# A change to a kernel

A Trainium2 kernel in Tile. Each change is traced through the code before it is run; then its result is given, and at the end why.

## The inputs

From the reference program:

~~~python
D_MODEL = 1024
BATCH = 1
SEQ = 2048
DEPTH = 1
DEC_BATCH = 8
DEC_SEQ = 8
PAST_LEN = 8192
PAGE_SIZE = 128
HEAD_DIM = 64
SWA_KV_HEADS = 2
SWA_GROUP = 3
SWA_WINDOW = 128
DIL_HEADS = 6
DIL_PATTERNS = ((128, 1), (512, 4), (2048, 16))
DIL_MAX_WINDOW = 2048
MEM_HEADS = 4
MEM_TOKENS = 256
BLK = 128
ROPE_THETA = 10000.0
EPS = 1e-6
SCALE = HEAD_DIM ** -0.5
Q_A = SWA_KV_HEADS * SWA_GROUP * HEAD_DIM
KV_A = SWA_KV_HEADS * HEAD_DIM
Q_B = DIL_HEADS * HEAD_DIM
KV_B = DIL_HEADS * HEAD_DIM
Q_X = MEM_HEADS * HEAD_DIM
IN_SIZES = (Q_A, KV_A, KV_A, Q_B, KV_B, KV_B, Q_X)
IN_WIDTH = Q_A + 2 * KV_A + Q_B + 2 * KV_B + Q_X
MIX_WIDTH = Q_A + Q_B + Q_X
D_FF = ((8 * D_MODEL + 3 * 256 - 1) // (3 * 256)) * 256
kernel_name = "hymba_swa_sink_dilated_memxattn_decoder_step"
_drawn_inputs = setup_inputs
def setup_inputs(seed: int = 0) -> dict:
    key = jax.random.key(seed)
    ks = jax.random.split(key, 24)
    f32 = jnp.float32
    lb_a = min(SWA_WINDOW, PAST_LEN)
    lb_b = min(DIL_MAX_WINDOW, PAST_LEN)
    def nrm(k, shape, scale=1.0):
        return scale * jax.random.normal(k, shape, f32)
    def gain(k):
        return 1.0 + 0.02 * jax.random.normal(k, (DEPTH, D_MODEL), f32)
    return {
        "x_prompt": nrm(ks[0], (BATCH, SEQ, D_MODEL)),
        "x_sample": nrm(ks[1], (DEC_BATCH, DEC_SEQ, D_MODEL)),
        "cache_swa_k": nrm(ks[2], (DEPTH, DEC_BATCH, lb_a, SWA_KV_HEADS, HEAD_DIM)),
        "cache_swa_v": nrm(ks[3], (DEPTH, DEC_BATCH, lb_a, SWA_KV_HEADS, HEAD_DIM)),
        "cache_dil_k": nrm(ks[4], (DEPTH, DEC_BATCH, lb_b, DIL_HEADS, HEAD_DIM)),
        "cache_dil_v": nrm(ks[5], (DEPTH, DEC_BATCH, lb_b, DIL_HEADS, HEAD_DIM)),
        "cache_mem_k": nrm(ks[6], (DEPTH, DEC_BATCH, MEM_TOKENS, MEM_HEADS, HEAD_DIM)),
        "cache_mem_v": nrm(ks[7], (DEPTH, DEC_BATCH, MEM_TOKENS, MEM_HEADS, HEAD_DIM)),
        "mem_prompt": nrm(ks[8], (BATCH, MEM_TOKENS, D_MODEL)),
        "g_pre_mix": gain(ks[9]),
        "w_in": nrm(ks[10], (DEPTH, D_MODEL, IN_WIDTH), D_MODEL ** -0.5),
        "sinks": nrm(ks[11], (DEPTH, SWA_KV_HEADS, SWA_GROUP)),
        "w_mem_kv": nrm(ks[12], (DEPTH, D_MODEL, 2 * MEM_HEADS * HEAD_DIM), D_MODEL ** -0.5),
        "w_o": nrm(ks[13], (DEPTH, MIX_WIDTH, D_MODEL), MIX_WIDTH ** -0.5),
        "g_post_mix": gain(ks[14]),
        "g_pre_ffn": gain(ks[15]),
        "w_gate": nrm(ks[16], (DEPTH, D_MODEL, D_FF), D_MODEL ** -0.5),
        "w_up": nrm(ks[17], (DEPTH, D_MODEL, D_FF), D_MODEL ** -0.5),
        "w_down": nrm(ks[18], (DEPTH, D_FF, D_MODEL), D_FF ** -0.5),
        "g_post_ffn": gain(ks[19]),
    }
def setup_inputs(seed=0):
    import zlib
    import numpy as np
    out = dict(_drawn_inputs(seed))
    spreads = {}
    factors = {'sinks': 6.486, 'g_post_mix': 3.463, 'g_pre_ffn': 3.414, 'g_post_ffn': 4.909}
    for name, (base, spread) in spreads.items():
        noise = np.random.default_rng([zlib.crc32(name.encode()), seed]).standard_normal(out[name].shape)
        drawn = base * np.exp(spread * noise) if base else spread * noise
        out[name] = __import__('jax').numpy.asarray(drawn.astype(out[name].dtype))
    for name, factor in factors.items():
        out[name] = (out[name] * factor).astype(out[name].dtype)
    return out
~~~

## The kernel

This version passes the check below. Parts that the changes do not touch are left out, as marked.

~~~python
import heapq
from contextlib import ExitStack
import numpy as np
import concourse.bass as bass
import concourse.tile as tile
from concourse import mybir
from concourse._compat import with_exitstack
from concourse.masks import make_identity
F32 = mybir.dt.float32
F32R = mybir.dt.float32r
BF16 = mybir.dt.bfloat16
AF = mybir.ActivationFunctionType
# ... lines 13 to 25 left out
PAT = (1, 4, 16)
# ... lines 27 to 70 left out
def body(ctx, tc, a, o, upto=9, dbg=None):
# ... lines 72 to 277 left out
    def group1(t, g):
# ... lines 279 to 297 left out
        if g < 2:
            zr = s1.tile([128, 384], F32, name="zr", bufs=2)
            s_ = rotary(s1, z, zr[:m].rearrange("p (h d e) -> p h d e", d=1, e=64), t, 6, m)
            for i, f in enumerate(s_):
# ... lines 302 to 374 left out
    def x_blocks(t):
# ... lines 376 to 383 left out
        def blk(h):
# ... lines 385 to 395 left out
            return dict(nk=256, oview=ident_view, q=qt[:, h, :], k1=KKx[:, h, :], k2=KLx[:, h, :],
# ... lines 397 to 519 left out
    PZ = dict(ps=ps1, z=ps1, nz=3, nT=2)
    Aq = []
    def a_dense(t, g, ZT):
# ... lines 523 to 529 left out
        if g == 0:
            ZT[t] = s2a.tile([128, 8, 2, 64], F32, name="za")
            for i, f in enumerate(rotary(s2a, z[:m, :320], ZT[t][:m, 0:5], t, 5, m)):
# ... lines 533 to 541 left out
        for i, f in enumerate(rotary(s2a, z[:m, :192], za[:m, 5:8], t, 3, m)):
# ... lines 543 to 588 left out
    def a_blocks(t, qa):
# ... lines 590 to 592 left out
        def blk(h):
# ... lines 594 to 614 left out
            return dict(nk=nk, oview=lambda x: x.rearrange("p (u j) -> p u j", j=128), q=qa[:, h, :],
# ... lines 616 to 640 left out
                nc.tensor.transpose(pt[:, j, :], nat[:, 4 * (i % 2) + j].rearrange("p d e -> p (d e)"), idn)
            if what == "q":
                sl.defer_t(stack_q(pt, st["Q"][:, s4]))
            else:
                sl.defer_t([lambda: nc.scalar.activation(st["K"][:, s4], pt, AF.Copy),
                            lambda: nc.vector.tensor_sub(st["L"][:, s4], pt, st["K"][:, s4].bitcast(F32))])
            if n == 1:
                load("q", 1)
        def loads():
            load("k", 0)
            load("k", 1)
            load("q", 0)
        return [loads] + [lambda n=n: run(n) for n in range(8)]
    def load_V(p, r):
        c = slice(p * 128, p * 128 + 128)
        dst = VB[r][:, :, 1:129]
        if r == 16:
            nc.sync.dma_start(dst, pdv.rearrange("(j c) e -> j c e", c=16)[:, :, c])
            return
        if r == 4:
            v = pdv.rearrange("(b j a c) e -> c b a j e", b=4, j=32, a=4, c=4)
        else:
            v = pdv.rearrange("(b j c) e -> b c j e", b=16, j=8, c=16)[None]
        for i in range(16):
            nc.sync.dma_start(dst[:, i, :], v[i // v.shape[1], i % v.shape[1], :, :, c])
    bn = [0]
    def b_blocks(h):
        st = BH[h]
        even = h % 2 == 0
        Q = st["Q"].rearrange("p t j -> p (t j)")
        os_ = {}
        def blk(pi, r, i):
            c, b = (i, 0) if r == 16 else divmod(i, 4) if r == 4 else (0, i)
            mc = 384 + 256 * pi
            s0 = c + r * 128 * b
            qs = slice(s0, s0 + r * 127 + 1, r)
            def keys(K):
                if r == 16:
                    return K[:, c, :]
                n = 32 if r == 4 else 8
                v = K.rearrange("p (a c) j -> p a c j", c=4)[:, :, c, :] if r == 4 else K
                if b == 0:
                    return v[:, :, 0:n]
                return v[:, :, n * (b - 1):n * (b + 1)].rearrange("p a (u j) -> p u a j", u=2)
            def oview(x):
                if r == 16:
                    return x
                n = 32 if r == 4 else 8
                if b == 0:
                    return x.rearrange("p (a j) -> p a j", j=n)
                return x.rearrange("p (u a j) -> p u a j", u=2, j=n)
            nk = 128 if b == 0 else 256
            mask = masks[:, 128:256] if r == 16 else masks[:, mc + 256 - nk:mc + 256]
            vs = [i] if nk == 128 else [i - 1, i]
            e = i % 8
            if e == 0:
                os_["t"] = s2.tile([128, 8, 66], F32, name="OS", bufs=3)
            OS = os_["t"]
            n = bn[0]
            bn[0] += 1
            def store():
                u = i // 8
                if r == 16:
                    dst = obs[pi].rearrange("(i c) h e -> i c h e", c=16)[:, 8 * u:8 * u + 8, h, :]
                    nc.sync.dma_start(dst, OS)
                elif r == 4:
                    dst = obs[pi].rearrange("(b i c) h e -> i c b h e", b=4, c=4)[:, 2 * u:2 * u + 2, :, h, :]
                    for q in range(2):
                        nc.sync.dma_start(dst[:, q], OS[:, 4 * q:4 * q + 4])
                else:
                    dst = obs[pi].rearrange("(b i) h e -> i b h e", i=128)[:, 8 * u:8 * u + 8, h, :]
                    nc.sync.dma_start(dst, OS)
            def post():
                if n % 4 == 3:
                    nc.scalar.activation(OS[:, e - 3:e + 1, 0:65], OB[:, :, 0:65], AF.Copy)
                if e == 7:
                    sl.defer(1, store)
                if i == 15 and h in (1, 3):
                    load_V(h // 2 + 1, r)
            return dict(nk=nk, oview=oview, q=Q[:, qs], k1=keys(st["K"]), k2=keys(st["L"]),
# ... lines 721 to 727 stand in the diff
    def bcast(pool, name, src, m=128):
        g = pool.tile([128, D], F32, name=name, bufs=1)
        nc.sync.dma_start(g[:m], bass.AP(tensor=src.tensor, offset=src.offset, ap=[[0, m], [1, D]]))
        return g
    CT, BST, CTT, X3, HN = {}, {}, {}, {}, {}
    def load_a(t):
        c, r0 = R["s"].tile([128, 512], F32, name="ca", bufs=3), t * 128
        CT[t, 0] = c
        nc.sync.dma_start(c[:, :384], cat[r0:r0 + 128, 0:384])
        nc.sync.dma_start(c[:, 384:], cat[r0:r0 + 128, 768:896])
    def load_b(t):
        r0 = t * 128
        b = BST[t] = R["s"].tile([128, 3, 6, 66], F32, name="bst", bufs=2)
        nc.sync.dma_start(b.rearrange("p a h e -> p a (h e)"), obs[:, r0:r0 + 128].rearrange("a p h e -> p a (h e)"))
        c = CT[t, 1] = R["s"].tile([128, 512], F32, name="cb", bufs=2)
        nc.sync.dma_start(c[:, :128], cat[r0:r0 + 128, 896:])
    def load_x3(t):
        X3[t] = R["n"].tile([128, D], F32, name="x3")
        nc.sync.dma_start(X3[t], xrows(t))
    def combine(t):
        b, ct = BST.pop(t), CT[t, 1]
        nt = R["s"].tile([128, 6], F32, name="c_nt", bufs=2)
        w = R["s"].tile([128, 3, 6], F32, name="c_w", bufs=2)
        l = R["s"].tile([128, 3, 6], F32, name="c_l", bufs=2)
        den = R["s"].tile([128, 6], F32, name="c_d", bufs=2)
        nm = b[:, :, :, 65]
        def s0():
            nc.vector.tensor_tensor(nt, nm[:, 0], nm[:, 1], op=OP.min)
            nc.vector.tensor_tensor(nt, nt, nm[:, 2], op=OP.min)
            nc.vector.tensor_sub(w, nt[:, None, :].to_broadcast([128, 3, 6]), nm)
            nc.scalar.activation(w, w, AF.Exp)
        def s1():
            nc.vector.tensor_mul(l[:, :, 0::2], w[:, :, 0::2], b[:, :, 0::2, 0])
            nc.vector.tensor_mul(l[:, :, 1::2], w[:, :, 1::2], b[:, :, 1::2, 64])
            nc.vector.tensor_add(den, l[:, 0], l[:, 1])
            nc.vector.tensor_add(den, den, l[:, 2])
            nc.vector.reciprocal(den, den)
            nc.vector.tensor_mul(w, w, den[:, None, :].to_broadcast([128, 3, 6]))
        def ov(par):
            return b[:, :, par::2, 1:65] if par == 0 else b[:, :, par::2, 0:64]
        def mul(par, eng):
            wv = w[:, :, par::2, None].to_broadcast([128, 3, 3, 64])
            eng.tensor_mul(ov(par), ov(par), wv)
        def add(par):
            cv = ct[:, 128:].rearrange("p (h e) -> p h e", e=64)[:, par::2]
            nc.vector.tensor_add(cv, ov(par)[:, 0], ov(par)[:, 1])
            nc.vector.tensor_add(cv, cv, ov(par)[:, 2])
        return [s0, s1, lambda: mul(0, nc.gpsimd), lambda: mul(1, nc.vector), lambda: add(1), lambda: add(0)]
    def split_T(src, dst, m, pt):
        for j in range(4):
            nc.tensor.transpose(pt[:, j, :m], src[:m, j * 128:(j + 1) * 128], idn[:m, :m])
        return [lambda: nc.scalar.activation(dst[:, 0, :, :m], pt[:, :, :m], AF.Copy),
                lambda: nc.vector.tensor_sub(dst[:, 1, :, :m], pt[:, :, :m], dst[:, 0, :, :m].bitcast(F32))]
    def cat_T(t, i):
        CTT[t, i] = R["s"].tile([128, 2, 4, 128], F32R, name=f"ctT{i}", bufs=2)
        pt = bank(PZ["ps"], PZ["nT"])
        sl.defer_t(split_T(CT.pop((t, i)), CTT[t, i], 128, pt))
    HT3 = {}
    def h_half(src, dst, m, pt, h):
        for j in range(4):
            k = 4 * h + j
            nc.tensor.transpose(pt[:, j, :m], src[:m, k * 128:(k + 1) * 128], idn[:m, :m])
        return [lambda: nc.scalar.activation(dst[:, 4 * h:4 * h + 4, :m], pt[:, :, :m], AF.Copy)]
    def h_T(t, h):
        if h == 0:
            HT3[t] = R["n"].tile([128, KT, 128], F32, name="hT3")
        pt = bank(PZ["ps"], PZ["nT"])
        sl.defer_t(h_half(HN[t], HT3[t], 128, pt, h))
        if h == 1:
            sl.defer(3, lambda: nc.sync.dma_start(hts[:, :, t * 128:t * 128 + 128], HT3.pop(t)))
    def norms(t, m, pool, mix, ss, x, gpo, gpre, d):
        x1 = pool.tile([128, D], F32, name="x1")
        h = pool.tile([128, D], F32, name="hn")
        HN[t] = h
        rr = {}
        def sq(hf):
            junk = pool.tile([128, D], BF16, name="junk3")
            nc.scalar.activation(junk[:m, :512], mix[hf][:m], AF.Square, accum_out=ss[:m, hf:hf + 1])
        def r1():
            nc.gpsimd.tensor_add(ss[:m, 0:1], ss[:m, 0:1], ss[:m, 1:2])
# ... lines 808 to 884 left out
    while pend_x or xq:
        if not xq:
            x_blocks(pend_x.pop(0))
        at1.step(xq.pop(0))
        sl.tick()
        if na < 17:
            na += next(ag)
    for _ in range(2):
        at1.step(None)
        sl.tick()
    sl.flush()
    ps1.release()
    s1.release()
    s2 = tc.alloc_tile_pool(name="s2", bufs=2, reuse_waits="tile")
    psz = tc.alloc_tile_pool(name="psz", bufs=2, space=PSUM, side="right", reuse_waits="tile")
    ps2 = tc.alloc_tile_pool(name="ps2", bufs=1, space=PSUM, reuse_waits="tile")
    PZ.update(ps=ps2, z=psz, nz=2, nT=1)
    at = Attn(s2, ps2, 3, 5, 2, (2, 3), True)
    OB = ps2.tile([128, 4, 66], F32, name="OB")
    masks = s2.tile([128, 896], F32, name="masks", bufs=1)
    nc.sync.dma_start(masks, a["c_masks"])
    nsink = s2.tile([128, 6], F32, name="nsink", bufs=1)
    nc.sync.dma_start(nsink, bass.AP(tensor=a["sinks"].tensor, offset=a["sinks"].offset, ap=[[0, 128], [1, 6]]))
    nc.gpsimd.tensor_scalar(nsink, nsink, -1.0, None, op0=OP.mult)
    VB = {}
    for r in PAT:
        VB[r] = s2.tile([128, 16, 130], F32, name=f"VB{r}", bufs=1)
        nc.gpsimd.memset(VB[r][:, :, 0:130:129], 1.0)
    BP = {1: tc.alloc_tile_pool(name="bo", bufs=1, reuse_waits="tile")}
    BP[0] = tc.alloc_tile_pool(name="be", bufs=1, reuse_waits="tile")
    prep = b_prep(0)
    prep.pop(0)()
    n = 0
    while prep:
        na += next(ag)
        sl.tick()
        n += 1
        if n > 14 and n % 5 == 0:
            prep.pop(0)()
            if len(prep) == 6:
                for r in PAT:
                    load_V(0, r)
        if Aq and n % 3 == 0:
            at.step(Aq.pop(0))
    nxt = b_prep(1)
    nxt.pop(0)()
    tail = None
    acc = 0.0
    nslot = n_end = 0
    na0 = na
    for h in range(6):
        prep = nxt
        if h == 5:
            BP[0].release()
        for n, blk in enumerate(b_blocks(h)):
            todo = [blk]
            acc += 96 / 232
            if acc >= 1 and Aq:
                acc -= 1
                todo.append(Aq.pop(0))
            for x in todo:
                at.step(x)
                sl.tick()
                nslot += 1
                if ag is not None:
                    while na < na0 + (272 - na0) * nslot / 318:
                        r = next(ag, None)
                        if r is None:
                            ag = None
                            break
                        if r == 0:
                            break
                        na += 1
                elif Aq:
                    n_end = nslot
                elif tail is None and nslot > n_end + 8 and h == 5:
                    s2a.release()
                    wap.release()
                    tail = tail_gen()
                elif tail is not None:
# ... lines 965 to 970 stand in the diff
                    nxt.pop(0)()
    if dbg:
        print("A end", n_end, nslot, tail is None, len(Aq), ag is None)
    for _ in tail:
        sl.tick()
    for _ in range(5):
# ... lines 977 to 984 stand in the diff
    s2.release()
    if upto < 3:
        R["s"].release()
        WO["pool"].release()
        R["n"].release()
        psz.release()
        return
    sfA = tc.alloc_tile_pool(name="sfA", bufs=2, reuse_waits="tile")
    GROUPS = [(0, 768), (768, 640), (1408, 704)]
    CH = [(0, 4), (4, 8), (8, 11), (11, 14), (14, 18), (18, 22)]
    hT = sfA.tile([128, 2, KT, 768], F32R, name="hT", bufs=1)
    class Weights:
        def __init__(self, jobs, load, split, nraw, nw, lag):
            self.jobs, self.load, self.split, self.nraw, self.nw, self.lag = jobs, load, split, nraw, nw, lag
            self.ld = self.sp = self.used = 0
            self.raw, self.w, self.at = {}, {}, {}
        def advance(self):
            n = self.sp
            if n < self.ld and sl.now >= self.at[n] + self.lag:
                if self.jobs[n][0] == "h":
                    if self.used == n:
                        self.split(self.raw.pop(n), *self.jobs[n])
                        self.sp += 1
                        self.used += 1
                elif n < self.used + self.nw:
                    self.w[n] = self.split(self.raw.pop(n), *self.jobs[n])
                    self.sp += 1
            if self.ld < len(self.jobs) and self.ld < self.sp + self.nraw:
                self.raw[self.ld] = self.load(*self.jobs[self.ld])
                self.at[self.ld] = sl.now
                self.ld += 1
        def get(self, n):
            assert self.sp > n, (n, self.sp, self.ld, self.used)
            return self.w[n]
        def done(self, n):
            self.w.pop(n)
            assert self.used == n
            self.used += 1
    wgu = [a["w_gate"].rearrange("(k p) c -> p k c", p=128), a["w_up"].rearrange("(k p) c -> p k c", p=128)]
    jobs_g = []
    for gi in range(3):
        jobs_g += [("h", gi, k) for k in range(KT)] + [("g", x, f) for f in range(NF) for x in range(2)]
    def load_g(kind, x, f):
        raw = sfA.tile([128, KT, 128], F32, name="rawg", bufs=2)
        if kind == "h":
            t0, n = GROUPS[x]
            nc.sync.dma_start(raw.rearrange("p k m -> p (k m)")[:, :n], hts[:, f, t0:t0 + n])
        else:
            nc.sync.dma_start(raw, wgu[x][:, :, f * 128:f * 128 + 128])
        return raw
    def split_g(raw, kind, x, f):
        if kind == "h":
            n = GROUPS[x][1]
            raw, w = raw.rearrange("p k m -> p (k m)")[:, :n], hT[:, :, f, :n]
        else:
            w = sfA.tile([128, 2, KT, 128], F32R, name="wg", bufs=2)
        nc.scalar.activation(w[:, 0], raw, AF.Copy)
        sl.defer(1, lambda: nc.vector.tensor_sub(w[:, 1], raw, w[:, 0].bitcast(F32)))
        return w
    WG = Weights(jobs_g, load_g, split_g, 2, 2, 8)
    ps3 = tc.alloc_tile_pool(name="ps3", bufs=2, space=PSUM, reuse_waits="tile")
    PZ.update(ps=ps3, nT=2)
# ... lines 1047 to 1062 stand in the diff
    E = NT - 3
    for t in range(E + 1):
        duty = {2: [lambda: load_b(t + 2)], 5: [lambda: cat_T(t + 3, 0)]}
        if t:
            duty[9 if t == 1 else 3] = [lambda: load_x3(t)]
        if t > 1:
            for h in range(2):
                duty[10 + 2 * h] = [lambda h=h: h_T(t - 1, h)]
        if t == 2:
            for h in range(2):
                duty[2 * h] = duty.get(2 * h, []) + [lambda h=h: h_T(0, h)]
        if t == 0:
            duty[2].append(lambda: cat_T(1, 1))
            duty[5].append(lambda: load_a(4))
            cb = {}
            parts = [(0, 1)]
        elif t < E:
            duty.setdefault(13, []).append(lambda: cat_T(t + 1, 1))
            cb = dict(zip(range(1, 7), combine(t + 1)))
            parts = [(t, 1), (t + 2, 0)]
            if t + 4 < NT:
                duty[5].append(lambda: load_a(t + 4))
            if t == E - 1:
                duty[7] = [lambda: cb.update(zip(range(8, 14), combine(t + 2)))]
        else:
            cb = {}
            duty[2].append(lambda: cat_T(t + 1, 1))
            duty[5] = []
            duty[9] = [lambda: cb.update(zip(range(10, 16), combine(t + 2)))]
            duty[17] = [lambda: load_x3(t + 1)]
            duty[18] = [lambda: cat_T(t + 2, 1)]
            for h in range(2):
                duty[27 + 2 * h] = [lambda h=h: h_T(t, h)]
            parts = [(t, 1), (t + 1, 1), (t + 2, 0), (t + 2, 1)]
        n = 0
        for part in parts:
            for _ in outproj(*part):
                sl.tick()
                if n in cb:
                    cb[n]()
                for f in duty.get(n, ()):
                    f()
                if t >= 9:
                    WG.advance()
                n += 1
    sl.defer(2, lambda: load_x3(NT - 1))
    R["s"].release()
    WO["pool"].release()
    if upto < 4:
        sl.flush()
        ps3.release()
        R["n"].release()
        sfA.release()
        psz.release()
        return
    O_AT = (1, 4)
    sf = tc.alloc_tile_pool(name="sf", bufs=1, reuse_waits="tile")
    PS = {}
    gpf = bcast(sf, "gpf", a["g_post_ffn"])
    Y = sf.tile([128, 6, D], F32, name="y")
    SSY = sf.tile([128, 6, 2], F32, name="ssy", bufs=2)
    sg = sf.tile([128, 768], F32, name="sg")
    def down_order(gi, ci):
        f0, f1 = CH[ci]
        return [("d", ch, f) for ch in range(2) for f in range(f0, f1)]
    jobs_d = []
    for gi in range(3):
        for ci in range(len(CH)):
            if (gi, ci) == O_AT:
                jobs_d += [("o", ch, k) for ch in range(2) for k in range(KT)]
            jobs_d += down_order(gi, ci)
    def load_d(kind, ch, k):
        raw = sf.tile([128, 512], F32, name="rawd", bufs=3)
        nc.sync.dma_start(raw, a["w_down" if kind == "d" else "w_o"][k * 128:k * 128 + 128, 512 * ch:512 * ch + 512])
        return raw
    def split_d(raw, *job):
        w = sf.tile([128, 2, 512], F32R, name="wd", bufs=5)
        nc.scalar.activation(w[:, 0], raw, AF.Copy)
        sl.defer(1, lambda: nc.vector.tensor_sub(w[:, 1], raw, w[:, 0].bitcast(F32)))
        return w
# ... lines 1143 to 1388 left out
    def gen_b(ss):
# ... lines 1390 to 1453 left out
        for b in range(NB):
# ... lines 1455 to 1457 left out
            for n, g in enumerate((0, 2, 1, 3)):
# ... lines 1459 to 1523 left out
            for (d, s_), (h, _) in zip(dst(1), dst(0)):
# ... lines 1525 to 1529 left out
            for n, i in enumerate(order):
# ... lines 1531 to 1642 left out
    for gi in range(3):
        for ci, (f0, f1) in enumerate(CH):
# ... lines 1645 to 1698 left out
~~~

## The check

Each version is built for the chip and then run in the instruction-level simulator with its race detector on. The run must end, and the outputs must be finite and agree with the reference within bounds. A version can fail by a data race, a semaphore race, a deadlock, NaN or inf, wrong values, a read of memory that it has not written, or a refusal by the build. The simulator fills memory that was never written with NaN and refuses most reads of bytes that still belong to an earlier tile. Tile gives a tile its slot at its first write; tiles of one tag take their slots in the order in which the code first writes them, while other ready work may be reordered; a deadlock over slots is found when the kernel is built.

## Change 1, to the kernel above

~~~diff
--- before.py
+++ after.py
@@ -721,7 +721,7 @@
                         mask=mask, init=BIG, nm=OS[:, e, 65:66],
                         v=[VB[r][:, x, 0:65] if even else VB[r][:, x, 65:130] for x in vs],
                         out=lambda: OB[:, n % 4, 0:65], post=post, pre=sl.flush_t if i == 0 else None)
-        for pi, r in enumerate(PAT):
+        for pi, r in sorted(enumerate(PAT), reverse=(PAT[0] == 1) == (h == 5)):
             for i in range(16):
                 yield blk(pi, r, i)
     WO, R = {}, {}
@@ -965,6 +965,8 @@
                     next(tail, None)
             if n > 4 * (8 - len(prep)) + 12 and prep and sl.now >= sl.last_t + 3:
                 prep.pop(0)()
+            if h == 5 and n > 45:
+                load_b(n - 46)
             if n == 45:
                 nxt = b_prep(h + 2) if h < 4 else []
                 if nxt:
@@ -977,8 +979,6 @@
         at.step(None)
         sl.tick()
     sl.flush()
-    load_b(0)
-    load_b(1)
     R["raw"].release()
     BP[1].release()
     ps2.release()
@@ -1047,16 +1047,16 @@
     R["gpo"] = bcast(R["n"], "gpo", a["g_post_mix"])
     R["gpre"] = bcast(R["n"], "gpre", a["g_pre_ffn"])
     load_x3(0)
-    cb = dict(zip(range(3, 15), combine(0) + combine(1)))
+    cb = dict(zip(range(12), combine(0) + combine(1)))
     n = 0
     for t in (1, 2):
         for _ in outproj(t, 0):
             sl.tick()
             if n in cb:
                 cb[n]()
-            if n == 4:
+            if n == 2:
                 cat_T(2, 0)
-            if n == 10:
+            if n == 8:
                 cat_T(0, 1)
             n += 1
     sl.flush_t()
~~~

### Trace

1. Hunks in order.
 - `b_blocks`: the pattern loop becomes `sorted(enumerate(PAT), reverse=(PAT[0] == 1) == (h == 5))`. It touches VB, masks, OS, OB and the order of the `obs` stores.
 - Head loop: `if h == 5 and n > 45: load_b(n - 46)`. It touches tags `bst` and `cb` (2 slots each) and reads `obs` and `cat`.
 - After `sl.flush()`: `load_b(0)` and `load_b(1)` are removed.
 - Output projection prologue: `combine` steps go from n = 3..14 to 0..11, `cat_T(2, 0)` from 4 to 2, `cat_T(0, 1)` from 10 to 8.

2. The order. `PAT[0] == 1` is True, so `reverse` equals `h == 5`. Heads 0 to 4 yield (0,1),(1,4),(2,16) as before. Head 5 yields (2,16),(1,4),(0,1). Each `pi` stays with its `r`, so `mc = 384 + 256 * pi` and `obs[pi]` remain matched.

3. Does reversal break the OB or OS grouping? `bn` is local to `b_blocks(h)` or shared, and every head has 48 blocks, so each pattern starts at a multiple of 4. `n % 4 == 3` coincides with e = 3 or 7, and `OS[:, e - 3:e + 1]` is 0:4 or 4:8. A new OS is made at e = 0. This is unaffected.

4. Are K, Q and V ready for r = 16 first at head 5? Prep runs for head 5 are popped during head 4, under `n > 4 * (8 - len(prep)) + 12`; with one left that is n > 40. `pre=sl.flush_t if i == 0` flushes the pending evacuations at head 5's first block, whichever pattern it is. V for pair 2 comes from `load_V(h // 2 + 1, r)` at h = 3, and head 4 has already used all three VB. Head 5 calls no `load_V`, so no refill sits ahead of a reader.

5. What must exist when `load_b(0)` is written? It reads `obs[:, 0:128]`, all three patterns and six heads. Heads 0 to 4 stored earlier. Head 5, r = 16 occupies n = 0..15, with stores posted by blocks 7 and 15. r = 4 occupies 16..31, with stores posted by 23 and 31. r = 1 occupies 32..47: block 39 stores u = 0, rows 0..1023, and block 47 stores u = 1, rows 1024..2047.
 `load_b(0)` needs block 39's store; so does `load_b(1)`, rows 128..255.

6. Is block 39's store written before n = 46? The Attn body is left out. The drain after the loop is five `at.step(None)` with ticks, followed by `sl.flush()`. If those five steps retire block 47, post for block 39 comes by step 44, and `sl.defer(1, store)` runs about tick 45. Head 5 adds no Aq steps once the tail has begun, and `load_b(0)` follows step and tick 46. That leaves roughly one tick of margin. A further deferral inside Attn could consume it, which the printed lines cannot exclude. With the store first in program order, Tile orders the read behind it by semaphore, as it did for the old calls; both DMAs sitting on the sync queue would not suffice.

7. Does the later u = 1 store collide with the loads? It writes rows 1024 and up; the loads take rows 0..255. They are disjoint, and no wait runs back from the store to a load, so no cycle on the sync queue appears.

8. Does `R["s"]` exist at n = 46? It is not created in the printed lines; the tail generator, left out, is the likely place. Tail starts at h = 5 once Aq is empty and 8 slots have passed. At 96/232 A blocks per B block, the pace target 318 falls near B block 225, in head 4, so the tail begins early in head 5 and has tens of `next` calls by n = 46.

9. Space: the old loads were written before `R["raw"]`, `BP[1]` and `s2` were released, so the same 2 × 4752 and 2 × 2048 bytes already coexisted with those pools. The `bst` and `cb` first-write order stays 0, 1; `load_b(2)` still comes in the t = 0 duty, after `combine(0)`.

10. The prologue shift. `combine(0)` runs at n = 0..5, ending with add(1), add(0), which complete `CT[0, 1]`; `combine(1)` runs at 6..11. `cat_T(0, 1)` at 8 transposes `CT[0, 1]` after n = 5, since `cb[n]()` precedes it. `cat_T(2, 0)` and `cat_T(0, 1)` remain six ticks apart, so their bank and `defer_t` spacing is unchanged. `cat_T(2, 0)` reuses the slot of tile 0's `ctT0`. `outproj(0, 0)` is not in the printed loops, so its reader lies in left-out earlier code; `outproj(1, 0)` reads the other slot. `combine(1)` on `CT[1, 1]` still precedes `cat_T(1, 1)` at t = 0.

11. Weighing: no fault follows from printed lines. The riskiest new access is `load_b(0)` against block 39's u = 0 store; the reversed order for head 5 plus the five-step drain bound closes it, subject to the hidden Attn latency. A pass is expected; if it fails, the likely form is a read of unwritten `obs` rows.

Verdict before the run: it passes the check (chance of passing: 83 in 100).

### Result

The version passed the check.

## Why change 1 passed

A near version produced NaN or inf:

~~~text
NonfiniteError: obs_70 has 8448 nan elements, 5.555555555555555%
~~~

From that version to this one:

~~~diff
--- before.py
+++ after.py
@@ -966,6 +966,6 @@
             if n > 4 * (8 - len(prep)) + 12 and prep and sl.now >= sl.last_t + 3:
                 prep.pop(0)()
-            if h == 5 and n in (43, 45):
-                load_b(n // 2 - 21)
+            if h == 5 and n > 45:
+                load_b(n - 46)
             if n == 45:
                 nxt = b_prep(h + 2) if h < 4 else []
~~~

The risky place is `load_b(0)`, moved inside head 5's block loop. It reads `obs[:, r0:r0 + 128]` over all three patterns and six heads.

The reversed `sorted(...)` puts r = 1 last, at n = 32 to 47. Rows 0 to 1023 of head 5 for r = 1 come only from the store posted by the block at n = 39 (`if e == 7: sl.defer(1, store)`). The read must therefore be written after that store, because Tile can order a read only behind a write already in the program.

`if h == 5 and n > 45` places the two loads at n = 46 and 47. The five `at.step(None)` calls that drain the loop bound the block lag at five steps. The post then comes by step 44 and the deferred store by about tick 45, before the load.

The near version used `n in (43, 45)`, so `load_b(0)` ran at n = 43. Its message reports 8448 NaN elements, 5.5555 %. A load view holds 3 · 128 · 6 · 66 = 152064 elements, and 8448 = 128 · 66 is exactly one head of one pattern. This is likely head 5 at r = 1, still unwritten; the message does not name the pair. Rows 1024 and up, stored last, are not read by these two loads.

The rule comes from the code's order and the message. The chip was not run.

The trace in hindsight. The forecast was right. Steps 5 and 6 decided it: they named the store at n = 39, bounded it by tick 45 and set it against the load at 46. Recounted: 4752 and 2048 bytes and the lag bound 39 + 5 = 44 agree with the code.

The one-tick margin in step 6 rested on the left-out Attn body. The result settles that the store precedes the load at n = 46, and the near run is consistent with it still being missing at 43. Steps 8 and 10 leaned on left-out code for where `R["s"]` is made and where `outproj(0, 0)` reads.

To carry over. When a load from a DRAM scratch tensor moves earlier into a software-pipelined loop, find the last deferred store to the rows it reads and add the block lag and the defer ticks, since Tile orders the load only behind stores already written.
